# A change to a kernel

A Trainium2 kernel in raw Bass. Each change is traced through the code before it is run; then its result is given, and at the end why.

## The inputs

From the reference program:

~~~python
D_MODEL = 1024
BATCH = 1
SEQ = 256
DEPTH = 1
GRID_W = 64
EPS = 1e-6
GLA_HEADS = 4
GLA_DK = 64
GLA_DV = 128
GLA_RANK = 16
GLA_NORMALIZER = 16.0
GLA_CHUNK = 64
ATT_HEADS = 8
ATT_KV_HEADS = 2
ATT_DH = 64
Q_BLOCK = 128
ROPE_THETA = 10000.0
N_EXPERTS = 32
TOP_K = 4
D_FF = D_MODEL
SWIGLU_ALPHA = 1.702
SWIGLU_LIMIT = 7.0
EXPERT_BLOCK = 256
GLA_QK = GLA_HEADS * GLA_DK
GLA_V = GLA_HEADS * GLA_DV
ATT_Q = ATT_HEADS * ATT_DH
ATT_KV = ATT_KV_HEADS * ATT_DH
D_MIX = GLA_V + ATT_Q
IN_SPLITS = (GLA_QK, GLA_QK, GLA_V, GLA_V, GLA_RANK, GLA_RANK, ATT_Q, ATT_KV, ATT_KV)
D_IN = GLA_QK * 2 + GLA_V * 2 + GLA_RANK * 2 + ATT_Q + ATT_KV * 2
kernel_name = "hybrid_gla_axialgqa_moe_encoder"
_drawn_inputs = setup_inputs
def setup_inputs(seed: int = 0) -> dict:
    key = jax.random.key(seed)
    ks = jax.random.split(key, 20)
    f32 = jnp.float32
    L = DEPTH
    def nrm(k, shape, scale):
        return jax.random.normal(k, shape, f32) * scale
    def gain(k, shape):
        return 1.0 + 0.05 * jax.random.normal(k, shape, f32)
    return {
        "x": nrm(ks[0], (BATCH, SEQ, D_MODEL), 1.0),
        "mix_norm_g": gain(ks[1], (L, D_MODEL)),
        "w_in": nrm(ks[2], (L, D_MODEL, D_IN), D_MODEL ** -0.5),
        "w_gate_f": nrm(ks[3], (L, GLA_RANK, GLA_QK), GLA_RANK ** -0.5),
        "b_gate_f": nrm(ks[4], (L, GLA_QK), 0.1),
        "w_gate_b": nrm(ks[5], (L, GLA_RANK, GLA_QK), GLA_RANK ** -0.5),
        "b_gate_b": nrm(ks[6], (L, GLA_QK), 0.1),
        "gla_head_g": gain(ks[7], (L, GLA_DV)),
        "q_norm_g": gain(ks[8], (L, ATT_DH)),
        "k_norm_g": gain(ks[9], (L, ATT_DH)),
        "w_out": nrm(ks[10], (L, D_MIX, D_MODEL), D_MIX ** -0.5),
        "ffn_norm_g": gain(ks[11], (L, D_MODEL)),
        "w_router": nrm(ks[12], (L, D_MODEL, N_EXPERTS), D_MODEL ** -0.5),
        "b_router": nrm(ks[13], (L, N_EXPERTS), 0.01),
        "w1": nrm(ks[14], (L, N_EXPERTS, D_MODEL, 2 * D_FF), D_MODEL ** -0.5),
        "b1": nrm(ks[15], (L, N_EXPERTS, 2 * D_FF), 0.02),
        "w2": nrm(ks[16], (L, N_EXPERTS, D_FF, D_MODEL), D_FF ** -0.5),
        "b2": nrm(ks[17], (L, N_EXPERTS, D_MODEL), 0.02),
        "final_norm_g": gain(ks[18], (D_MODEL,)),
    }
def setup_inputs(seed=0):
    import zlib
    import numpy as np
    out = dict(_drawn_inputs(seed))
    spreads = {}
    factors = {'q_norm_g': 4.03, 'k_norm_g': 3.393, 'b1': 5.42, 'b2': 6.244}
    for name, (base, spread) in spreads.items():
        noise = np.random.default_rng([zlib.crc32(name.encode()), seed]).standard_normal(out[name].shape)
        drawn = base * np.exp(spread * noise) if base else spread * noise
        out[name] = __import__('jax').numpy.asarray(drawn.astype(out[name].dtype))
    for name, factor in factors.items():
        out[name] = (out[name] * factor).astype(out[name].dtype)
    return out
~~~

## The kernel

This version passes the check below. Parts that the changes do not touch are left out, as marked.

~~~python
from contextlib import ExitStack
import numpy as np
import concourse.bass as bass
from concourse import mybir
F32 = mybir.dt.float32
I32 = mybir.dt.int32
U32 = mybir.dt.uint32
BF16 = mybir.dt.bfloat16
ALU = mybir.AluOpType
ACT = mybir.ActivationFunctionType
AX = mybir.AxisListType
P = 128
SEQ = 256
TILES = SEQ // P
D = 1024
KD = D // P
# ... lines 17 to 21 left out
HEADS, KV_HEADS, DH = 8, 2, 64
ROPE_THETA = 10000.0
EXPERTS, TOP_K, FF = 32, 4, 1024
PARTS = 3
ALPHA, LIMIT = 1.702, 7.0
# ... lines 27 to 36 left out
CAP = 64
GROUPS = P // CAP
ROUNDS = SEQ // CAP
FG = FF // GROUPS
SUB = FG // P
SLOTS = 8
SLOT = 4096
B_ROWS = PARTS * EXPERTS
CONSTS = 4
LATE = 2
# ... lines 47 to 52 stand in the diff
W1_ROWS = SLOT // (2 * FF)
W2_ROWS = SLOT // D
W1_CHUNKS = KD // W1_ROWS
W2_CHUNKS = FF // (W2_ROWS * P)
PER_EXPERT = W1_CHUNKS + W2_CHUNKS
UNROLL = 4
PER_BODY = UNROLL * PER_EXPERT
PAIR = 2
WRITTEN = 2
BIAS_AT, RESIDUAL_AT = 5, 7
W1_RUN = PAIR * W1_ROWS
# ... lines 64 to 69 left out
def shape_constants():
    p = np.arange(P)
    ident = np.eye(P)
# ... lines 73 to 77 left out
    before = as_bf16_pairs(p[:, None] < p[None, :])
    ones = as_bf16_pairs(np.ones((P, P), bool))
    keep = np.tile((np.arange(2 * SEQ) % CHUNK != 0) * 1.0, (P, 1))
    half = DH // 4
# ... lines 82 to 92 left out
def encoder_layer(nc, x, w_in, w_out, w_router, w1, b1, w2, b2, gate_w, columns, rows, final_g,
                  c_keep, c_front, later, split, out):
    ctx = ExitStack()
    with ctx:
        def sb(name, shape, dt=F32):
            return ctx.enter_context(nc.sbuf_tensor(name, shape, dt))[tuple(slice(None) for _ in shape)]
        def sem(name):
            return ctx.enter_context(nc.semaphore(name))
# ... lines 101 to 104 left out
        ident, slots = ckeep[:, 0:P], ckeep[:, P:2 * P]
# ... lines 106 to 110 left out
        b2_sb = biases[B_ROWS:P, :]
# ... lines 112 to 116 left out
        stat = sb("stat", [P, 144])
# ... lines 118 to 189 left out
        gated = back(TILES, P)
        gatedT = back(TILES, P)
# ... lines 192 to 195 left out
        glu = back(FG)
        lin = back(FG)
        sig = back(FG)
        hidT = back(SUB, P)
        part0 = back(TILES * D // 2).bitcast(BF16).rearrange("p (t d) -> p t d", d=D)
        part_sb = back(TILES, P)
        gateT = part_sb.rearrange("p t c -> p (t c)")
        res = back(D // GROUPS)
        reuse = Carve(work, at_glu)
        left = reuse(TILES, D)
        assert back.at <= WORK
        b1_wide = tok.rearrange("p t d -> p (t d)")
        parts12 = tok.bitcast(BF16).rearrange("p t (i d) -> p t i d", i=PARTS - 1)
        parts = [[part0[:, t, :]] + [parts12[:, t, i, :] for i in range(PARTS - 1)] for t in range(TILES)]
# ... lines 210 to 234 stand in the diff
        MIX = (2, 5)
        VALUES, BACKWARD = 6, 7
        PARTS_BANK = (6, 0)
        block = ctx.enter_context(nc.Block())
        def slot_of(c):
            return (c - EARLY) % SLOTS
        def first_slot_of(c):
            return c % SLOTS
        def slot(s):
            return ring[:, s * SLOT:(s + 1) * SLOT]
        def halves(tile, i):
            n = W2_ROWS // GROUPS
            return tile.rearrange("p (m r) -> p m r", r=W2_ROWS)[:, :, i * n:(i + 1) * n]
        def by_row(chunk, width):
            return chunk.rearrange("p (r n) -> p r n", n=width)
        @block.sync
        def _(sp):
            sp.dma_start(h[:, 0, :], x[0:P, :]).then_inc(S.x0_in, 16)
            sp.dma_start(h[:, 1, :], x[P:SEQ, :]).then_inc(S.x1_in, 16)
            for k in range(KD):
                sp.dma_start(w_in_sb[:, k, :], w_in[k * P:(k + 1) * P, :]).then_inc(win_in[k], 16)
                if k == 5:
                    sp.dma_start(cfront, c_front).then_inc(S.const_in, 16)
                    sp.dma_start(row, rows).then_inc(S.const_in, 16)
                    sp.dma_start(wg[0:2 * RANK, :], gate_w).then_inc(S.const_in, 16)
                    sp.dma_start(ckeep[:, P:], c_keep[:, P:]).then_inc(S.const_in, 16)
                if k == 1:
                    for i in range(PARTS):
# ... lines 263 to 269 stand in the diff
                                 columns[r:P:W1_RUN, KD + u:2 * KD:W1_RUN],
                                 allow_slow_non_contiguous=True).then_inc(S.pairs_in, 16)
            for kv in range(KV_HEADS):
                sp.dma_start(w_out_att[kv * DH:(kv + 1) * DH, :, :],
                             w_out[GLA_V + kv * 4 * DH:GLA_V + (kv + 1) * 4 * DH, :].rearrange("(b p) n -> p b n", p=DH))\
                    .then_inc(S.w_out_att_in, 16)
            sp.dma_start(w_out_gla, w_out[0:GLA_V, :].rearrange("(k p) n -> p k n", p=P)).then_inc(S.w_out_gla_in, 16)
            def rows_of(e, r):
                if r < W1_CHUNKS:
                    return w1[e].rearrange("(c p r) n -> c p (r n)", p=P, r=W1_RUN)[r // PAIR]
                return w2[e].rearrange("(p r) n -> p (r n)", r=W2_RUN)
            def load(to, loaded, e, r):
                sp.dma_start(to, rows_of(e, r)[:, r % PAIR * SLOT:(r % PAIR + 1) * SLOT]).then_inc(loaded, 16)
            def load_pieces(to, e, r):
                for i in range(GROUPS):
                    n = SLOT // GROUPS
                    at = r % PAIR * SLOT + i * n
# ... lines 287 to 298 left out
            sp.wait_ge(S.ogla_ps, 1)
            for i in range(EARLY):
                load_early(i)
            sp.wait_ge(S.att_used, 1)
            first_ring(6)
            sp.wait_ge(S.h_ps, 2 * TILES)
            first_ring(7)
# ... lines 306 to 312 stand in the diff
            for c in range(PEELED, WRITTEN * PER_BODY):
                refill_first(c, slot_of(c), SLOTS)
            sp.wait_ge(S.extra_done, 1)
            rounds = sp.value_load(extra[0:1, 0:1], min_val=0, max_val=ROUNDS - 1)
            bodies = EXPERTS // UNROLL
            last = rounds * bodies + (bodies - 1)
            with sp.Fori(WRITTEN, last) as it:
                for u in range(0, PER_BODY, PAIR):
# ... lines 321 to 343 left out
        def _(pool):
# ... lines 345 to 351 left out
            def rsqrt(to, of, n):
                return pool.tensor_tensor(to, of, minus_half[:, 0:n], ALU.pow)
# ... lines 354 to 361 left out
            rsqrt(stat[:, 28:48], stat[:, 8:28], 20).then_inc(S.hrstd_done, 1)
            pool.wait_ge(S.const_in, 16 * CONSTS)
            pool.wait_ge(S.swish_done, TILES)
            sg8 = sg.rearrange("p t (h d) -> p (t h) d", d=DV)
            pool.tensor_tensor(sg8, sg8, head_g.rearrange("p (o d) -> p o d", o=1).broadcast_to([P, TILES * GLA_HEADS, DV]),
                               ALU.mult).then_inc(S.sg_done, 1)
# ... lines 368 to 383 stand in the diff
            act.wait_ge(S.x0_in, 16)
            nc.scalar.activation(rot.rearrange("p a b -> p (a b)")[:, 0:D], h[:, 0, :], ACT.Square,
                                 accum_out=stat[:, 0:1]).then_inc(S.sq_done, 1)
            act.wait_ge(S.col_in, 16)
            for k in (2, 3, 6, 7):
                act.wait_ge(S.xT_ps, k // 2 + 1)
                nc.scalar.activation(turned[:, k, :], bank[7][:, (k % 2) * SEQ:(k % 2 + 1) * SEQ], ACT.Copy,
                                     scale=mix_g[:, k:k + 1]).then_inc(S.xT_a, 1)
# ... lines 392 to 394 left out
            def query_out(t):
                nc.scalar.activation(raw[:, t, 0:ATT_Q].rearrange("p (b k d) -> p k b d", k=KV_HEADS, d=DH),
                                     bank[3 + t][:, :].rearrange("p (k b d) -> p k b d", k=KV_HEADS, d=DH), ACT.Copy,
                                     scale=stat[:, 4 + t:5 + t]).then_inc(S.raw_sb, 1)
            act.wait_ge(S.pass1, 2)
            query_out(0)
            for t in range(TILES):
                inv = stat[:, 4 + t:5 + t]
                nc.scalar.activation(raw[:, t, ATT_Q:QK], bank[0][:, t * SEQ:t * SEQ + ATT_KV], ACT.Copy,
                                     scale=inv).then_inc(S.raw_sb, 1)
                nc.scalar.activation(av[:, t, :], bank[0][:, t * SEQ + ATT_KV:(t + 1) * SEQ], ACT.Copy,
                                     scale=inv).then_inc(S.raw_sb, 1)
# ... lines 407 to 474 left out
            def square(t, nb):
                act.wait_ge(S.h_done, 2 * t + nb + 1)
                cols = slice(nb * 512, (nb + 1) * 512)
                nc.scalar.activation(left[:, t, cols], h[:, t, cols], ACT.Square,
                                     accum_out=stat[:, 8 + 2 * t + nb:9 + 2 * t + nb]).then_inc(S.hsq, 1)
            def turned_out(t, half, b):
                act.wait_ge(S.hT_ps, 2 * t + half + 1)
                nc.scalar.activation(hT[t][:, half * 4:half * 4 + 4, :],
                                     bank[b][:, :].rearrange("p (k t) -> p k t", t=P), ACT.Copy).then_inc(S.hT_a, 1)
            def router_parts(t):
                act.wait_ge(S.parts_ps, t + 1)
                nc.scalar.activation(part_sb[:, t, :], bank[PARTS_BANK[t]][:, 0:P], ACT.Copy).then_inc(S.part_sb_done, 1)
# ... lines 487 to 507 stand in the diff
                nc.scalar.activation(weight[:, t, :], logit[:, t, 0:EXPERTS], ACT.Exp, bias=stat[:, 6 + t:7 + t])\
                    .then_inc(S.wexp_done, 1)
            def expert(n):
                act.wait_ge(S.glu_ready, n + 1)
                nc.scalar.activation(sig, glu, ACT.Sigmoid, scale=ALPHA).then_inc(S.sig_ready, 1)
                act.wait_ge(S.hidT_ps, n + 1)
                nc.scalar.activation(hidT, bank[5][:, :].rearrange("p (s q) -> p s q", q=P), ACT.Copy)\
                    .then_inc(S.hidT_sb, 1)
                act.wait_ge(S.gatedT_ps, n + 1)
                nc.scalar.activation(gatedT, bank[7][:, 0:SEQ].rearrange("p (t q) -> p t q", q=P), ACT.Copy)\
# ... lines 518 to 524 stand in the diff
            rounds = act.value_load(extra[0:1, 0:1], min_val=0, max_val=ROUNDS - 1)
            with act.Fori(1, rounds * bodies + (bodies - 1)) as it:
                for q in range(UNROLL):
                    expert(it * UNROLL + q)
            final = rounds * EXPERTS + (EXPERTS - 1)
            for q in range(UNROLL - 1):
                expert(rounds * EXPERTS + (EXPERTS - UNROLL + q))
            for i in range(GROUPS):
                act.wait_ge(S.glu_ready, final + (i + 1))
                nc.scalar.activation(halves(sig, i), halves(glu, i), ACT.Sigmoid, scale=ALPHA).then_inc(S.sig_ready, 1)
                act.wait_ge(S.hidT_ps, final + (i + 1))
                nc.scalar.activation(hidT[:, 2 * i:2 * i + 2, :], bank[(6, 2)[i]][:, 0:SEQ].rearrange("p (r q) -> p r q", q=P), ACT.Copy)\
                    .then_inc(S.hidT_sb, 1)
            act.wait_ge(S.gatedT_ps, final + 1)
            nc.scalar.activation(gatedT, bank[7][:, 0:SEQ].rearrange("p (t q) -> p t q", q=P), ACT.Copy)\
                .then_inc(S.gatedT_sb, 1)
            act.wait_ge(S.chunk_used, (final + 1) * PER_EXPERT)
            nc.scalar.activation(res, bank[6][:, :], ACT.Copy).then_inc(S.res_ready, 1)
# ... lines 543 to 549 stand in the diff
            act.wait_ge(S.combined, rounds * (TILES * EXPERTS) + (TILES * (EXPERTS - 1) + 2))
# ... lines 551 to 557 stand in the diff
            act.dma_start(out[P:SEQ, 0:512], tok[:, 1, 0:512]).then_inc(S.stored, 16)
        @block.vector
        def _(dve):
            steps = [0]
            def step(ins):
                steps[0] += 1
                ins.then_inc(S.dve_step, 1)
                dve.wait_ge(S.dve_step, steps[0])
            def mean_eps(out_, in_, n):
                return nc.vector.tensor_scalar(out_, in_, 1.0 / n, EPS, ALU.mult, ALU.add)
# ... lines 568 to 602 left out
            for i, g in enumerate((q_g, k_g)):
                scale = DH ** -0.5 if i == 0 else 1.0
# ... lines 605 to 662 left out
            half = 2 * SEQ
# ... lines 664 to 795 left out
            def bias_select(n):
                nc.vector.tensor_scalar(sel, slots[0:B_ROWS, 0:CAP], 0.0, pick[0:B_ROWS, bass.ds(n, 1)], ALU.mult, ALU.add)\
                    .then_inc(S.sel_ready, 1)
            def add_h(t, nb):
                dve.wait_ge(S.h_ps, 2 * t + nb + 1)
                cols = slice(nb * 512, (nb + 1) * 512)
                nc.vector.tensor_tensor(h[:, t, cols], bank[Y[2 * t + nb]][:, :], h[:, t, cols], ALU.add).then_inc(S.h_done, 1)
            def turned_out(t, half, b):
                dve.wait_ge(S.hT_ps, 2 * t + half + 1)
                nc.vector.tensor_copy(hT[t][:, half * 4:half * 4 + 4, :],
                                      bank[b][:, :].rearrange("p (k t) -> p k t", t=P)).then_inc(S.hT_v, 1)
            def mean_square(t):
# ... lines 808 to 817 stand in the diff
                nc.vector.tensor_scalar(stat[:, 6 + t:7 + t], top[:, t, TOP_K:TOP_K + 1], -1.0, None, ALU.mult).then_inc(S.top_done, 1)
                step(nc.vector.match_replace(picked[:, t, :], top[:, t, :], logit[:, t, :], -SENTINEL))
# ... lines 820 to 834 stand in the diff
            dve.wait_ge(S.marks, 2)
            choose(0)
# ... lines 837 to 845 stand in the diff
                nc.vector.tensor_tensor(parts[1][2][:, cols], left[:, 1, cols], parts[1][1][:, cols], ALU.subtract)\
                    .then_inc(S.part2_t1, 1)
            left_over(0)
            def first_mask(t):
                dve.wait_ge(S.rank_ps, t + 1)
                step(nc.vector.scalar_tensor_tensor(rank_t[:, t, 0:EXPERTS], bank[(1, 7)[t]][:, 0:EXPERTS], 1.0, chosen[:, t, :],
                                                    ALU.add, ALU.mult))
                nc.vector.tensor_scalar(onehot[:, t, :], slots[:, 0:CAP], rank_t[:, t, 0:1], None, ALU.is_equal)\
# ... lines 854 to 879 left out
            def gather_mask(n):
                for t in range(TILES):
                    last = nc.vector.tensor_scalar(onehot[:, t, :], slots[:, 0:CAP], rank_t[:, t, bass.ds(n, 1)], None,
                                                   ALU.is_equal)
                last.then_inc(S.onehot_ready, 1)
            def gathered_out(n):
                dve.wait_ge(S.gathered, n + 1)
                nc.vector.tensor_tensor(xg.rearrange("p (k c) -> p k c", c=CAP), bank[6][:, :].rearrange("p (k c) -> p k c", c=CAP),
                                        ffn_pairs.rearrange("p (k o) -> p k o", o=1).broadcast_to([P, KD, CAP]), ALU.mult)\
                    .then_inc(S.xg_ready, 1)
            def half_out(half, b):
                n = KD // 2
                dve.wait_ge((S.half_gathered, S.gathered)[half], 1)
                nc.vector.tensor_tensor(xg.rearrange("p (k c) -> p k c", c=CAP)[:, half * n:(half + 1) * n, :],
# ... lines 894 to 905 stand in the diff
                nc.vector.tensor_scalar(glu, bank[2][:, :], LIMIT, None, ALU.min).then_inc(S.glu_ready, 1)
                nc.vector.tensor_scalar(lin, bank[5][:, :], LIMIT, -LIMIT, ALU.min, ALU.max).then_inc(S.dve_step, 1)
                dve.wait_ge(S.dve_step, n * 2 + (base + 1))
                nc.vector.scalar_tensor_tensor(lin, lin, 1.0, glu, ALU.add, ALU.mult).then_inc(S.dve_step, 1)
                dve.wait_ge(S.dve_step, n * 2 + (base + 2))
                dve.wait_ge(S.sig_ready, n + 1)
                nc.vector.tensor_tensor(lin, lin, sig, ALU.mult).then_inc(S.hid_ready, 1)
                gathered_out(n + 1)
                bias_select(n + 1)
# ... lines 915 to 918 left out
            left_over(1)
            last_part(1)
            tables()
            half_out(1, 6)
# ... lines 923 to 930 stand in the diff
            rounds = dve.value_load(extra[0:1, 0:1], min_val=0, max_val=ROUNDS - 1)
            with dve.Fori(1, rounds * bodies + (bodies - 1)) as it:
                for q in range(UNROLL):
                    expert(it * UNROLL + q)
            final = rounds * EXPERTS + (EXPERTS - 1)
            for q in range(UNROLL - 1):
                expert(rounds * EXPERTS + (EXPERTS - UNROLL + q))
            dve.wait_ge(S.gatedT_ps, final)
# ... lines 939 to 943 left out
            for i in range(GROUPS):
                lin_i = halves(lin, i)
# ... lines 946 to 948 left out
                nc.vector.scalar_tensor_tensor(lin_i, lin_i, 1.0, halves(glu, i), ALU.add, ALU.mult).then_inc(S.dve_step, 1)
                dve.wait_ge(S.dve_step, final * 2 + (base + 2 * i + 2))
                dve.wait_ge(S.sig_ready, final + (i + 1))
                nc.vector.tensor_tensor(lin_i, lin_i, halves(sig, i), ALU.mult).then_inc(S.hid_ready, 1)
            def gained(t, nb):
                cols = slice(nb * 512, (nb + 1) * 512)
                nc.vector.tensor_tensor(tok[:, t, cols], bank[Y[2 * t + nb]][:, :], fin_g[:, cols], ALU.mult).then_inc(S.y_gained, 1)
            def mean_y(t):
# ... lines 957 to 976 stand in the diff
        @block.tensor
        def _(pe):
            mm = nc.tensor.matmul
            def warm(n):
                for _ in range(n):
                    mm(bank[0][:, 0:P], ones, ones, start=True, stop=True)
            pe.wait_ge(S.marks, 1)
# ... lines 984 to 1258 left out
            mm(bank[7][:, 0:EXPERTS], before_b, chosen[:, 1, :], start=False, stop=True).then_inc(S.rank_ps, 1)
            mm(bank[4][:, 0:EXPERTS], ones_b, chosen[:, 1, :], start=False, stop=True).then_inc(S.count_ps, 1)
            def turn_gates():
                pe.wait_ge(S.tables_done, 1)
                for t in range(TILES):
                    last = nc.tensor.transpose(bank[7][:, t * P:(t + 1) * P], gate_t[:, t, 0:P], ident)
                last.then_inc(S.gateT_ps, 1)
            def add_row(i):
# ... lines 1267 to 1273 stand in the diff
                c, r = divmod(k, W1_ROWS)
                return parts[t][i].rearrange("p (c m r) -> p c m r", m=P, r=W1_RUN)[:, c // PAIR, :, c % PAIR * W1_ROWS + r]
            def first_gather(half, t):
                if half == 0 and t == 0:
                    keep_busy(4)
# ... lines 1279 to 1287 stand in the diff
                                  skip_group_check=True)
                if t == 1:
                    last.then_inc((S.half_gathered, S.gathered)[half], 1)
            def gather(n):
                pe.wait_ge(S.onehot_ready, n + 1)
                pe.wait_ge(S.xg_ready, n)
                if not isinstance(n, int) or n >= 2:
                    pe.wait_ge(S.res_ready, n - 1)
                for k in range(KD):
                    for i in range(PARTS):
                        for t in range(TILES):
                            last = mm(bank[6][:, k * CAP:(k + 1) * CAP], rows_of(t, i, k), onehot[:, t, :],
                                      start=i == 0 and t == 0, stop=i == PARTS - 1 and t == TILES - 1)
                last.then_inc(S.gathered, 1)
            def add_h(i):
                t, nb = divmod(i, 2)
                mm(bank[Y[i]][:, :], ident, h[:, t, nb * 512:(nb + 1) * 512], start=False, stop=False, skip_group_check=True)
            def combine(i, start=False, stop=False):
                t, j = divmod(i, 2)
                last = mm(bank[Y[i]][:, :], gatedT[j * CAP:(j + 1) * CAP, t, :], res[j * CAP:(j + 1) * CAP, :],
                          start=start, stop=stop, skip_group_check=True)
                if j == 1:
                    last.then_inc(S.combined, 1)
            def nth_in_body(u):
                return (u + SLOTS - EARLY) // SLOTS + (1 if slot_of(u) >= SLOTS - EARLY else 0)
            def loaded(q, r, it, final_body):
# ... lines 1314 to 1319 stand in the diff
                    if c < EARLY_AT + EARLY:
                        pe.wait_ge(early_in[c - EARLY_AT], 16)
                        return early[c - EARLY_AT]
                    pe.wait_ge(slot_in[slot_of(c)], ((c - EARLY) // SLOTS + 1) * 16)
                    return slot(slot_of(c))
                s = slot_of(u)
                if final_body:
                    singles = (WRITTEN * PER_BODY - 1 - EARLY - s) // SLOTS + 1
                    pe.wait_ge(slot_in[s], (singles + nth_in_body(u)) * 16)
                elif r % PAIR == 0:
                    pe.wait_ge(pair_in[s // PAIR], (it * LOADS_PER_BODY + (nth_in_body(u) - WRITTEN * LOADS_PER_BODY)) * 16)
                return slot(s)
            def slot_for(q, r):
                return slot(slot_of(q * PER_EXPERT + r))
            def last_hidden(n, q):
                def turn(i):
                    pe.wait_ge(S.hid_ready, n + (i + 1))
                    apart = lin.rearrange("p (m r) -> p m r", r=W2_ROWS)
                    for r in range(2):
                        last = nc.tensor.transpose(bank[(6, 2)[i]][:, r * P:(r + 1) * P], apart[:, :, 2 * i + r], ident)
                    last.then_inc(S.hidT_ps, 1)
                def second_layer(s, r):
                    chunk = by_row(slot_for(q, W1_CHUNKS + s), D)
# ... lines 1343 to 1352 left out
                turn(0)
                for s in range(W2_CHUNKS):
                    for r in range(W2_ROWS):
                        if r % 2 == 0:
                            pe.wait_ge(piece_in[FINE.index(W1_CHUNKS + s) * GROUPS + r // 2], 16)
                            pe.wait_ge(S.hidT_sb, n + (1 if s == 0 and r == 0 else 2))
                        if s == 0 and r == 1:
# ... lines 1360 to 1365 stand in the diff
                else:
                    start_hidden(n)
                    pe.wait_ge(S.xg_ready, n + 1)
                for c in range(W1_CHUNKS):
                    if first and c == W1_CHUNKS // 2:
                        pe.wait_ge(S.xg_ready, 1)
                    fine = final and c in FINE
                    chunk = by_row(slot_for(q, c) if fine else loaded(q, c, it, final_body), 2 * FF)
                    for r in range(W1_ROWS):
                        k = c * W1_ROWS + r
                        if fine:
                            pe.wait_ge(piece_in[FINE.index(c) * GROUPS + r], 16)
                        for j in range(GROUPS):
                            for g in range(2):
# ... lines 1380 to 1385 stand in the diff
                    if first and c == 1:
# ... lines 1387 to 1400 stand in the diff
                pe.wait_ge(S.hid_ready, n + 1)
                apart = lin.rearrange("p (m r) -> p m r", r=W2_ROWS)
                for r in range(W2_ROWS):
# ... lines 1404 to 1413 stand in the diff
                pe.wait_ge(S.hidT_sb, n + 1)
                pe.wait_ge(S.xg_ready, n + 2)
                for s in range(W2_CHUNKS):
                    chunk = by_row(loaded(q, W1_CHUNKS + s, it, final_body), D)
                    for r in range(W2_ROWS):
                        for j in range(GROUPS):
                            last = mm(bank[6][j * CAP:(j + 1) * CAP, :], hidT[:, r, s * CAP:(s + 1) * CAP],
# ... lines 1421 to 1482 left out
~~~

## The check

Each version is built for the chip and then run in the instruction-level simulator with its race detector on. The run must end, and the outputs must be finite and agree with the reference within bounds. A version can fail by a data race, a semaphore race, a deadlock, NaN or inf, wrong values, a read of memory that it has not written, or a refusal by the build. The simulator fills memory that was never written with NaN and refuses most reads of bytes that still belong to an earlier tile.

## Change 1, to the kernel above

~~~diff
--- before.py
+++ after.py
@@ -47,6 +47,7 @@
 SENTINEL = 3e38
 WORK = 14080
 EARLY = 2
+HALVED = 2
 EARLY_AT = 25
 FINE = (3, 4, 5)
 PEELED = EARLY_AT + EARLY + SLOTS
@@ -210,25 +211,27 @@
         hT = [turned[:, :, 0:P], tok[:, 1, :].rearrange("p (k t) -> p k t", t=P)]
         ffn_pairs = sb("ffn_pairs", [P, KD])
         bank = [ctx.enter_context(nc.psum_tensor(f"bank{i}", [P, 512], F32))[:, :] for i in range(8)]
-        names = """x0_in x1_in ident_done col_in const_in late_in w_out_att_in w_out_gla_in fin_g_in b1_in b2_in pairs_in stored
+        names = """x0_in x1_in ident_done col_in const_in late_in w_out_att_in w_out_gla_in fin_g_in b1_in pairs_in stored
             sq_done var_done rstd_done xT_ps xT_v xT_a diag_done rms_ps rms_sb pass1 pass2 pass3
             zg_tok zgT_ps zg_sb gqk_sb raw_sb raw_sq hvar_done hrstd_done rope_done wr_done
             gates_ps gates_sb gabs gln arg_done exp_done gla_ready kk_done
             gv_sb gr_sb gr_sig swish_done sg_done qkT_ps qkT_sb
             score_ps nmax_done prob_done prob_normed probT_ps probT_a probT_v attT_ps attT_sb att_used
             backward_ps mix_ps mix_a mix_done ogla_ps ogla_sq ogla_var ogla_rstd ogla_sb
-            glaT_ps glaT_v glaT_a h_ps h_done hsq var2 rstd2 hT_ps hT_v hT_a
-            part0_t0 left_t0 part1_t0 part2_t0 part0_t1 left_t1 part1_t1 part2_t1
+            glaT_ps glaT_v glaT_a h_ps h_done hsq hT_ps hT_v hT_a
+            part12_t0 part0 left_done part1_t1 part2_t1
             parts_ps part_sb_done logit_ps top_done wexp_done chosen_done rank_ps count_ps tables_done gateT_ps gateT_sb extra_done
             onehot_ready onehot_first half_gathered half_xg gathered xg_ready glu_ready sig_ready hid_ready combined
             gated_ready gatedT_ps gatedT_sb hidT_ps hidT_sb res_ready chunk_used
-            y_gained ysq ysum var3 fin_a fin_v
-            dve_step pool_step b1_split marks sel_ready""".split()
+            y_gained ysum fin_a fin_v
+            dve_step pool_step b1_split marks sel_ready
+            lead_glu lead_sig lead_hid lead_hidT_ps lead_hidT_sb row_used""".split()
         S = type("Semaphores", (), {n: sem(n) for n in names})
         win_in = [sem(f"win_in{k}") for k in range(KD)]
         slot_in = [sem(f"slot_in{s}") for s in range(SLOTS)]
         pair_in = [sem(f"pair_in{s}") for s in range(SLOTS // PAIR)]
         piece_in = [sem(f"piece_in{i}") for i in range(GROUPS * len(FINE))]
+        half_in = [sem(f"half_in{i}") for i in range(HALVED)]
         early_in = [sem(f"early_in{s}") for s in range(EARLY)]
         Y = (0, 1, 3, 4)
         PAIR_BANKS = ((0, 1), (3, 4))
@@ -263,7 +266,7 @@
                         sp.dma_start(b1_wide[i * EXPERTS:(i + 1) * EXPERTS, :], b1).then_inc(S.b1_in, 16)
             sp.dma_start(later_sb, later).then_inc(S.late_in, 16)
             sp.dma_start(wr_sb, w_router.rearrange("p (k e) -> p k e", e=EXPERTS)).then_inc(S.late_in, 16)
-            sp.dma_start(b2_sb, b2).then_inc(S.b2_in, 16)
+            sp.dma_start(b2_sb, b2).then_inc(S.pairs_in, 16)
             for u in range(W1_RUN):
                 for r in range(W1_RUN):
                     sp.dma_start(ffn_pairs[u * P // W1_RUN:(u + 1) * P // W1_RUN, r:KD:W1_RUN],
@@ -306,7 +309,19 @@
             def refill_first(c, s, behind):
                 sp.wait_ge(S.chunk_used, c - behind + 1)
                 load(slot(s), slot_in[s], c // PER_EXPERT, c % PER_EXPERT)
-            for c in range(SLOTS, EARLY_AT):
+            for c in range(SLOTS, SLOTS + HALVED):
+                e, rr = divmod(c, PER_EXPERT)
+                s = first_slot_of(c)
+                n = SLOT // W1_ROWS
+                for i in range(W1_ROWS):
+                    at = rr % PAIR * SLOT + i * n
+                    if i < W1_ROWS - 1:
+                        sp.wait_ge(S.row_used, c - SLOTS + 1)
+                    else:
+                        sp.wait_ge(S.chunk_used, c - SLOTS + 1)
+                    sp.dma_start(slot(s)[:, i * n:(i + 1) * n], rows_of(e, rr)[:, at:at + n])\
+                        .then_inc((half_in[c - SLOTS], slot_in[s])[i], 16)
+            for c in range(SLOTS + HALVED, EARLY_AT):
                 refill_first(c, first_slot_of(c), SLOTS)
             for c in range(EARLY_AT + EARLY, PEELED):
                 refill_first(c, slot_of(c), SLOTS + EARLY)
@@ -368,16 +383,16 @@
             pool.wait_ge(S.ogla_var, 1)
             rsqrt(stat[:, 56:64], stat[:, 48:56], 8).then_inc(S.ogla_rstd, 1)
             for t in range(TILES):
-                pool.wait_ge(S.var2, t + 1)
-                rsqrt(stat[:, 4 + t:5 + t], stat[:, 2 + t:3 + t], 1).then_inc(S.rstd2, 1)
+                pool.wait_ge(S.var_done, TILES + t + 1)
+                rsqrt(stat[:, 4 + t:5 + t], stat[:, 2 + t:3 + t], 1).then_inc(S.rstd_done, 1)
                 if t == 0:
-                    pool.wait_ge(S.left_t0, 1)
-                    pool.tensor_copy(parts[0][1], left[:, 0, :]).then_inc(S.part1_t0, 1)
-                    pool.wait_ge(S.part1_t0, 1)
-                    pool.tensor_tensor(parts[0][2], left[:, 0, :], parts[0][1], ALU.subtract).then_inc(S.part2_t0, 1)
-            for t in range(TILES):
-                pool.wait_ge(S.var3, t + 1)
-                rsqrt(stat[:, 4 + t:5 + t], stat[:, 2 + t:3 + t], 1).then_inc(S.rstd2, 1)
+                    pool.wait_ge(S.left_done, 1)
+                    pool.tensor_copy(parts[0][1], left[:, 0, :]).then_inc(S.part12_t0, 1)
+                    pool.wait_ge(S.part12_t0, 1)
+                    pool.tensor_tensor(parts[0][2], left[:, 0, :], parts[0][1], ALU.subtract).then_inc(S.part12_t0, 1)
+            for t in range(TILES):
+                pool.wait_ge(S.var_done, 2 * TILES + t + 1)
+                rsqrt(stat[:, 4 + t:5 + t], stat[:, 2 + t:3 + t], 1).then_inc(S.rstd_done, 1)
         @block.scalar
         def _(act):
             act.dma_start(col, columns).then_inc(S.col_in, 16)
@@ -487,21 +502,21 @@
             square(0, 0)
             square(0, 1)
             turned_out(0, 1, 1)
-            act.wait_ge(S.rstd2, 1)
-            nc.scalar.activation(parts[0][0], h[:, 0, :], ACT.Copy, scale=stat[:, 4:5]).then_inc(S.part0_t0, 1)
+            act.wait_ge(S.rstd_done, TILES + 1)
+            nc.scalar.activation(parts[0][0], h[:, 0, :], ACT.Copy, scale=stat[:, 4:5]).then_inc(S.part0, 1)
             square(1, 0)
             turned_out(1, 0, 7)
             router_parts(0)
             square(1, 1)
             router_parts(1)
-            act.wait_ge(S.rstd2, 2)
+            act.wait_ge(S.rstd_done, 2 * TILES)
             for nb in range(2):
                 cols = slice(nb * 512, (nb + 1) * 512)
-                nc.scalar.activation(parts[1][0][:, cols], h[:, 1, cols], ACT.Copy, scale=stat[:, 5:6]).then_inc(S.part0_t1, 1)
+                nc.scalar.activation(parts[1][0][:, cols], h[:, 1, cols], ACT.Copy, scale=stat[:, 5:6]).then_inc(S.part0, 1)
             act.wait_ge(S.parts_ps, 2)
             for nb in range(2):
                 cols = slice(nb * 512, (nb + 1) * 512)
-                act.wait_ge(S.left_t1, nb + 1)
+                act.wait_ge(S.left_done, nb + 2)
                 nc.scalar.activation(parts[1][1][:, cols], left[:, 1, cols], ACT.Copy).then_inc(S.part1_t1, 1)
             for t in range(TILES):
                 act.wait_ge(S.top_done, t + 1)
@@ -518,7 +533,22 @@
                     .then_inc(S.gatedT_sb, 1)
                 act.wait_ge(S.chunk_used, (n + 1) * PER_EXPERT)
                 nc.scalar.activation(res, bank[6][:, :], ACT.Copy).then_inc(S.res_ready, 1)
-            for n in range(UNROLL):
+            def turned_half(i):
+                act.wait_ge((S.lead_hidT_ps, S.hidT_ps)[i], 1)
+                nc.scalar.activation(hidT[:, 2 * i:2 * i + 2, :],
+                                     (bank[7][:, SEQ:2 * SEQ], bank[2][:, 0:SEQ])[i].rearrange("p (r q) -> p r q", q=P),
+                                     ACT.Copy).then_inc((S.lead_hidT_sb, S.hidT_sb)[i], 1)
+            act.wait_ge(S.lead_glu, 1)
+            nc.scalar.activation(halves(sig, 0), halves(glu, 0), ACT.Sigmoid, scale=ALPHA).then_inc(S.lead_sig, 1)
+            act.wait_ge(S.gatedT_ps, 1)
+            nc.scalar.activation(gatedT, bank[7][:, 0:SEQ].rearrange("p (t q) -> p t q", q=P), ACT.Copy).then_inc(S.gatedT_sb, 1)
+            act.wait_ge(S.glu_ready, 1)
+            nc.scalar.activation(halves(sig, 1), halves(glu, 1), ACT.Sigmoid, scale=ALPHA).then_inc(S.sig_ready, 1)
+            turned_half(0)
+            turned_half(1)
+            act.wait_ge(S.chunk_used, PER_EXPERT)
+            nc.scalar.activation(res, bank[6][:, :], ACT.Copy).then_inc(S.res_ready, 1)
+            for n in range(1, UNROLL):
                 expert(n)
             bodies = EXPERTS // UNROLL
             act.wait_ge(S.extra_done, 1)
@@ -543,7 +573,7 @@
             def square_y(i):
                 t, nb = divmod(i, 2)
                 nc.scalar.activation(left[:, t, nb * 512:(nb + 1) * 512], bank[Y[i]][:, :], ACT.Square,
-                                     accum_out=stat[:, 8 + i:9 + i]).then_inc(S.ysq, 1)
+                                     accum_out=stat[:, 8 + i:9 + i]).then_inc(S.hsq, 1)
             act.wait_ge(S.combined, rounds * (TILES * EXPERTS) + (TILES * (EXPERTS - 1) + 1))
             square_y(0)
             square_y(1)
@@ -551,7 +581,7 @@
             square_y(2)
             square_y(3)
             for t in range(TILES):
-                act.wait_ge(S.rstd2, TILES + t + 1)
+                act.wait_ge(S.rstd_done, 2 * TILES + t + 1)
                 act.wait_ge(S.y_gained, t + 1)
                 nc.scalar.activation(tok[:, t, 0:512], tok[:, t, 0:512], ACT.Copy, scale=stat[:, 4 + t:5 + t]).then_inc(S.fin_a, 1)
             act.wait_ge(S.fin_a, TILES)
@@ -808,10 +838,10 @@
                 dve.wait_ge(S.hsq, 2 * t + 2)
                 step(mean_eps(stat[:, t:t + 1], stat[:, 8 + 2 * t:9 + 2 * t], D))
                 nc.vector.scalar_tensor_tensor(stat[:, 2 + t:3 + t], stat[:, 9 + 2 * t:10 + 2 * t], 1.0 / D, stat[:, t:t + 1],
-                                               ALU.mult, ALU.add).then_inc(S.var2, 1)
+                                               ALU.mult, ALU.add).then_inc(S.var_done, 1)
             def choose(t):
                 dve.wait_ge(S.logit_ps, t + 1)
-                dve.wait_ge(S.rstd2, t + 1)
+                dve.wait_ge(S.rstd_done, TILES + t + 1)
                 step(nc.vector.scalar_tensor_tensor(logit[:, t, 0:EXPERTS], bank[PARTS_BANK[t]][:, SEQ:SEQ + EXPERTS],
                                                     stat[:, 4 + t:5 + t], router_b, ALU.mult, ALU.add))
                 step(nc.vector.max(top[:, t, :], logit[:, t, :]))
@@ -820,15 +850,15 @@
                 nc.vector.tensor_scalar(chosen[:, t, :], picked[:, t, 0:EXPERTS], -SENTINEL, None, ALU.is_equal)\
                     .then_inc(S.chosen_done, 1)
             bias_select(0)
-            dve.wait_ge(S.pairs_in, 16 * W1_RUN * W1_RUN)
+            dve.wait_ge(S.pairs_in, 16 * (W1_RUN * W1_RUN + 1))
             add_h(0, 0)
             add_h(0, 1)
             mean_square(0)
             add_h(1, 0)
             turned_out(0, 0, 0)
-            dve.wait_ge(S.part0_t0, 1)
+            dve.wait_ge(S.part0, 1)
             nc.vector.scalar_tensor_tensor(left[:, 0, :], h[:, 0, :], stat[:, 4:5], parts[0][0], ALU.mult, ALU.subtract)\
-                .then_inc(S.left_t0, 1)
+                .then_inc(S.left_done, 1)
             add_h(1, 1)
             turned_out(1, 1, 4)
             mean_square(1)
@@ -837,9 +867,9 @@
             choose(1)
             def left_over(nb):
                 cols = slice(nb * 512, (nb + 1) * 512)
-                dve.wait_ge(S.part0_t1, nb + 1)
+                dve.wait_ge(S.part0, nb + 2)
                 nc.vector.scalar_tensor_tensor(left[:, 1, cols], h[:, 1, cols], stat[:, 5:6], parts[1][0][:, cols],
-                                               ALU.mult, ALU.subtract).then_inc(S.left_t1, 1)
+                                               ALU.mult, ALU.subtract).then_inc(S.left_done, 1)
             def last_part(nb):
                 cols = slice(nb * 512, (nb + 1) * 512)
                 dve.wait_ge(S.part1_t1, nb + 1)
@@ -894,12 +924,14 @@
                                         bank[b][:, half * n * CAP:(half + 1) * n * CAP].rearrange("p (k c) -> p k c", c=CAP),
                                         ffn_pairs[:, half * n:(half + 1) * n].rearrange("p (k o) -> p k o", o=1)
                                         .broadcast_to([P, n, CAP]), ALU.mult).then_inc((S.half_xg, S.xg_ready)[half], 1)
-            def expert(n):
-                dve.wait_ge(S.gatedT_ps, n)
+            def gated_out(n):
                 for t in range(TILES):
                     last = nc.vector.tensor_scalar(gated[:, t, :], slots, rank_t[:, t, bass.ds(n, 1)],
                                                    gate_t[:, t, bass.ds(n, 1)], ALU.is_equal, ALU.mult)
                 last.then_inc(S.gated_ready, 1)
+            def expert(n):
+                dve.wait_ge(S.gatedT_ps, n)
+                gated_out(n)
                 dve.wait_ge(S.gathered, n + 1)
                 gather_mask(n + 1)
                 dve.wait_ge(S.chunk_used, n * PER_EXPERT + W1_CHUNKS)
@@ -923,8 +955,22 @@
             later_rounds()
             dve.wait_ge(S.gateT_ps, 1)
             nc.vector.tensor_copy(gateT[B_ROWS:P, :], bank[7][B_ROWS:P, 0:SEQ]).then_inc(S.gateT_sb, 1)
-            base = steps[0]
-            for n in range(UNROLL):
+            gated_out(0)
+            dve.wait_ge(S.gathered, 1)
+            gather_mask(1)
+            dve.wait_ge(S.chunk_used, W1_CHUNKS)
+            for i in range(GROUPS):
+                glu_i, lin_i, sig_i = (halves(v, i) for v in (glu, lin, sig))
+                nc.vector.tensor_scalar(glu_i, halves(bank[2][:, :], i), LIMIT, None, ALU.min).then_inc((S.lead_glu, S.glu_ready)[i], 1)
+                step(nc.vector.tensor_scalar(lin_i, halves(bank[5][:, :], i), LIMIT, -LIMIT, ALU.min, ALU.max))
+                if i == 1:
+                    gathered_out(1)
+                step(nc.vector.scalar_tensor_tensor(lin_i, lin_i, 1.0, glu_i, ALU.add, ALU.mult))
+                dve.wait_ge((S.lead_sig, S.sig_ready)[i], 1)
+                nc.vector.tensor_tensor(lin_i, lin_i, sig_i, ALU.mult).then_inc((S.lead_hid, S.hid_ready)[i], 1)
+            bias_select(1)
+            base = steps[0] - 2
+            for n in range(1, UNROLL):
                 expert(n)
             bodies = EXPERTS // UNROLL
             dve.wait_ge(S.extra_done, 1)
@@ -957,20 +1003,20 @@
                 nc.vector.tensor_tensor(stat[:, t:t + 1], stat[:, 8 + 2 * t:9 + 2 * t], stat[:, 9 + 2 * t:10 + 2 * t], ALU.add)\
                     .then_inc(S.ysum, 1)
                 dve.wait_ge(S.ysum, t + 1)
-                mean_eps(stat[:, 2 + t:3 + t], stat[:, t:t + 1], D).then_inc(S.var3, 1)
+                mean_eps(stat[:, 2 + t:3 + t], stat[:, t:t + 1], D).then_inc(S.var_done, 1)
             def scaled(t):
-                dve.wait_ge(S.rstd2, TILES + t + 1)
+                dve.wait_ge(S.rstd_done, 2 * TILES + t + 1)
                 nc.vector.scalar_tensor_tensor(tok[:, t, 512:D], bank[Y[2 * t + 1]][:, :], stat[:, 4 + t:5 + t], fin_g[:, 512:D],
                                                ALU.mult, ALU.mult).then_inc(S.fin_v, 1)
             dve.wait_ge(S.fin_g_in, 16)
             dve.wait_ge(S.combined, rounds * (TILES * EXPERTS) + (TILES * (EXPERTS - 1) + 1))
-            dve.wait_ge(S.ysq, 1)
+            dve.wait_ge(S.hsq, 2 * TILES + 1)
             gained(0, 0)
-            dve.wait_ge(S.ysq, 2)
+            dve.wait_ge(S.hsq, 2 * TILES + 2)
             mean_y(0)
-            dve.wait_ge(S.ysq, 3)
+            dve.wait_ge(S.hsq, 2 * TILES + 3)
             gained(1, 0)
-            dve.wait_ge(S.ysq, 4)
+            dve.wait_ge(S.hsq, 2 * TILES + 4)
             mean_y(1)
             scaled(0)
             scaled(1)
@@ -1267,7 +1313,7 @@
                 t, nb = divmod(i, 2)
                 if i == 0:
                     pe.wait_ge(S.gateT_sb, 1)
-                    pe.wait_ge(S.b2_in, 16)
+                    pe.wait_ge(S.pairs_in, 16 * (W1_RUN * W1_RUN + 1))
                 mm(bank[Y[i]][:, :], gateT[B_ROWS:P, t * P:(t + 1) * P], b2_sb[:, nb * 512:(nb + 1) * 512],
                    start=False, stop=False, skip_group_check=True)
             def rows_of(t, i, k):
@@ -1279,9 +1325,9 @@
                 pe.wait_ge((S.onehot_first, S.onehot_ready)[t], 1)
                 for i in range(PARTS):
                     if t == 1:
-                        pe.wait_ge((S.part0_t1, S.part1_t1, S.part2_t1)[i], half + 1)
+                        pe.wait_ge(*((S.part0, half + 2), (S.part1_t1, half + 1), (S.part2_t1, half + 1))[i])
                     elif half == 0:
-                        pe.wait_ge((S.part0_t0, S.part1_t0, S.part2_t0)[i], 1)
+                        pe.wait_ge(*((S.part0, 1), (S.part12_t0, 1), (S.part12_t0, 2))[i])
                     for k in range(half * KD // 2, (half + 1) * KD // 2):
                         last = mm(bank[(3, 6)[half]][:, k * CAP:(k + 1) * CAP], rows_of(t, i, k), onehot[:, t, :],
                                   start=t == 0 and i == 0 and k % 4 == 0, stop=t == TILES - 1 and i == PARTS - 1,
@@ -1314,6 +1360,8 @@
                 u = q * PER_EXPERT + r
                 if isinstance(it, int):
                     c = it * PER_BODY + u
+                    if SLOTS <= c < SLOTS + HALVED:
+                        pe.wait_ge(half_in[c - SLOTS], 16)
                     if c < EARLY_AT:
                         pe.wait_ge(slot_in[first_slot_of(c)], (c // SLOTS + 1) * 16)
                         return slot(first_slot_of(c))
@@ -1360,6 +1408,35 @@
                             turn(1)
                         last = second_layer(s, r)
                     last.then_inc(S.chunk_used, 1)
+            def first_hidden():
+                def turn(i):
+                    pe.wait_ge((S.lead_hid, S.hid_ready)[i], 1)
+                    apart = lin.rearrange("p (m r) -> p m r", r=W2_ROWS)
+                    for r in range(2):
+                        to = (bank[7][:, SEQ:2 * SEQ], bank[2][:, 0:SEQ])[i][:, r * P:(r + 1) * P]
+                        last = nc.tensor.transpose(to, apart[:, :, 2 * i + r], ident)
+                    last.then_inc((S.lead_hidT_ps, S.hidT_ps)[i], 1)
+                pe.wait_ge(S.gated_ready, 1)
+                pe.wait_ge(S.gateT_sb, 1)
+                for t in range(TILES):
+                    last = nc.tensor.transpose(bank[7][:, t * P:(t + 1) * P], gated[:, t, :], ident)
+                last.then_inc(S.gatedT_ps, 1)
+                gather(1)
+                turn(0)
+                pe.wait_ge(S.xg_ready, 2)
+                pe.wait_ge(S.lead_hidT_sb, 1)
+                for s in range(W2_CHUNKS):
+                    chunk = by_row(loaded(0, W1_CHUNKS + s, 0, False), D)
+                    for r in range(W2_ROWS):
+                        if s == 0 and r == 1:
+                            turn(1)
+                        if s == 0 and r == 2:
+                            pe.wait_ge(S.hidT_sb, 1)
+                        for j in range(GROUPS):
+                            last = mm(bank[6][j * CAP:(j + 1) * CAP, :], hidT[:, r, s * CAP:(s + 1) * CAP],
+                                      chunk[:, r, j * 512:(j + 1) * 512], start=s == 0 and r == 0,
+                                      stop=s == W2_CHUNKS - 1 and r == W2_ROWS - 1, skip_group_check=True)
+                    last.then_inc(S.chunk_used, 1)
             def expert(n, q, it, first=False, second=False, rows=None, final=False, final_body=False):
                 if first:
                     pe.wait_ge(S.half_xg, 1)
@@ -1380,6 +1457,8 @@
                                 last = mm(bank[(2, 5)[g]][j * CAP:(j + 1) * CAP, :], xg[:, k * CAP:(k + 1) * CAP],
                                           of_group(chunk[:, r, :], g, j), start=False, stop=k == KD - 1,
                                           skip_group_check=True)
+                        if first and c < HALVED and r < W1_ROWS - 1:
+                            last.then_inc(S.row_used, 1)
                     last.then_inc(S.chunk_used, 1)
                     if first and c == 0:
                         first_gather(1, 1)
@@ -1387,14 +1466,16 @@
                         turn_gates()
                     if rows:
                         rows(c)
+                if first:
+                    first_hidden()
+                    return
                 if not final:
                     gather(n + 1)
-                if not first:
-                    pe.wait_ge(S.res_ready, n)
-                    if second:
-                        pe.wait_ge(S.extra_done, 1)
-                    for i in range(4):
-                        combine(i, start=second)
+                pe.wait_ge(S.res_ready, n)
+                if second:
+                    pe.wait_ge(S.extra_done, 1)
+                for i in range(4):
+                    combine(i, start=second)
                 if final:
                     last_hidden(n, q)
                     return
@@ -1404,10 +1485,7 @@
                     last = nc.tensor.transpose(bank[5][:, r * P:(r + 1) * P], apart[:, :, r], ident)
                 last.then_inc(S.hidT_ps, 1)
                 pe.wait_ge(S.gated_ready, n + 1)
-                if first:
-                    pe.wait_ge(S.gateT_sb, 1)
-                else:
-                    pe.wait_ge(S.gatedT_sb, n)
+                pe.wait_ge(S.gatedT_sb, n)
                 for t in range(TILES):
                     last = nc.tensor.transpose(bank[7][:, t * P:(t + 1) * P], gated[:, t, :], ident)
                 last.then_inc(S.gatedT_ps, 1)
~~~

### Trace

1. Hunks in order.
   - HALVED=2 is added.
   - Semaphores are merged: var2/var3 into var_done, rstd2 into rstd_done, ysq into hsq, b2_in into pairs_in, part0_*/left_* into part0/left_done, part1_t0/part2_t0 into part12_t0. Five lead_*, row_used and half_in are new.
   - SP: chunks 8 and 9 load in two row pieces.
   - Pool: waits are renumbered.
   - ACT: part0/left counts change, and expert 0 is written out in halves, reading banks 7, 2 and 6.
   - DVE: var_done/rstd_done counts, gated_out, a halved expert 0 on banks 2 and 5, and base = steps-2.
   - PE: merged waits, a half_in wait, first_hidden using banks 7, 6 and 2, row_used, and an early return for the first expert.

2. Semaphore total. Eleven names leave (b2_in, var2, rstd2, four _t0, part0_t1, left_t1, ysq, var3). The new ones are part12_t0, part0, left_done, five lead_*, row_used and two half_in, also eleven. The total is unchanged.

3. Merged counts. hsq: square gives 1 to 4 and square_y gives 5 to 8, all on ACT. DVE waits for 5, 6, 7, 8. part0 reaches 1 for tile 0, then 2 and 3; readers wait for 1, `nb + 2` and `half + 2`. left_done has the same shape on DVE. part12_t0 goes 1, 2 on Pool. var_done and rstd_done assume two earlier increments per name; those lines are left out, but the two tiles and `TILES + t + 1` fit together. The later increments stay on DVE and Pool respectively.

4. pairs_in. W1_RUN = 2*2 = 4, so 16 pair DMAs plus b2 make 17, or 272. Both printed waits ask for the full `16 * (W1_RUN * W1_RUN + 1)` = 272. No partial count can satisfy them.

5. Can a half load overwrite a live row? For c=8, slot 0, i=0 writes columns 0:2048 after row_used >= 1, which fires after the r=0 matmuls of chunk 0. i=1 writes 2048:4096 after chunk_used >= 1. For c=9 both counts are 2. Source: c=8 gives e=1, rr=2, at=0 and 2048; c=9 gives rr=3, at=4096 and 6144. PE waits `half_in[c - SLOTS]` at 16 and slot_in at 32, so both halves have landed. c=16 returns to slot 0 behind chunk_used >= 9, after PE has used c=8. Closed.

6. dve_step. Let S0 be the step count before. The halved expert makes four steps, so S0+4, and base = S0+2. Expert 1 waits for 2+base+1 = S0+5, its own first increment. Correct.

7. Could expert 0 deadlock? DVE: gated_out(0), gather_mask(1) (onehot_ready 2), then half 0 gives lead_glu; ACT gives lead_sig; DVE gives lead_hid. PE: gatedT, gather(1) (needs onehot_ready 2, xg_ready 1), turn(0). DVE half 1: glu_ready, lin, gathered_out(1) needs gathered 2, which PE issues before turn(0). ACT gives sig_ready after gatedT_ps and before turned_half(0). PE turn(1) waits hid_ready. Every wait has a producer that can proceed.

8. SBUF in first_hidden. hidT rows 0,1 are read after lead_hidT_sb; rows 2,3 after hidT_sb at r == 2. Within DVE each stt waits for its step, and the multiply follows another step wait and the sigmoid. gated is rewritten after gatedT_ps >= 1; xg after gathered 2, which follows the first-layer reads. left overlays glu, lin, sig and hidT, but PE consumed every part before chunk_used reached 4. Closed.

9. Banks 6, 2 and 5. gather(1) rewrites bank 6 after xg_ready 1, i.e. after half_out(1, 6) read it. The second layer starts on bank 6 after xg_ready 2. turn(1) writes bank 2 after hid_ready 1, later than both DVE half reads. ACT's read of bank 2 ends before hidT_sb 1, which PE awaits before expert 1. The bank 5 reads also precede hid_ready.

10. Bank 7. PE transposes gated into `bank[7][:, t * P:(t + 1) * P]`, raising gatedT_ps. ACT then does `nc.scalar.activation(gatedT, bank[7][:, 0:SEQ]...)`. Meanwhile PE goes on to gather(1), then turn(0), which writes `bank[7][:, SEQ:2 * SEQ]`. The bytes differ (columns 0:256 and 256:512), but the bank and all four quadrants are the same. Is ACT's read finished by then?

11. Waits before turn(0): onehot_ready 2 and xg_ready 1 in gather(1), both DVE increments made with no regard to ACT's copy; then lead_hid 1. That increment follows lead_sig, which ACT raises before its gatedT copy. gatedT_sb is not awaited in first_hidden; expert 1 awaits it much later. sig_ready does follow the copy on ACT, but reaches PE only through hid_ready in turn(1). No chain orders the copy before turn(0).

12. Does it overlap in time? The copy starts after the half sigmoid; DVE still has a multiply to do after lead_sig, and PE has 48 gather matmuls. The copy of 256 elements probably ends first, but that is timing, not order. The Trainium skill's PSUM page says a TensorE write with a ScalarE read in one bank and quadrant collides even at disjoint columns, and that guarding must go by bank and quadrant. The rest of the code keeps that discipline: DVE waits hsq before gained reads the same Y bank that ACT read.

13. Bank 7 afterwards: expert 1 writes it after gatedT_sb 1 and after lead_hidT_sb, so later use is ordered.

14. Weighing: the counts, slots, steps and waits agree. The one open place is the ACT read of bank 7 columns 0:256 against PE's turn(0) write in the same bank. A detector that judges by order would report it on every schedule; one that judges only by overlap would probably let it through. The forecast is a data race as a PSUM bank conflict, with moderate confidence.

Verdict before the run: it fails with a data race (chance of passing: 42 in 100).

### Result

The version failed with a data race.

~~~text
PsumBankConflict: PSUM bank conflict (core 0): PE WRITE(bank7) and the earlier Activation READ(bank7) both use PSUM bank 7, partitions 0-31, and nothing orders them: the earlier instruction is Activation instruction #71 and engine PE is only synchronized with Activation instructions through #70.
Prior Instruction I-602 : ACT Activation wait:S[gatedT_ps]>=1 out=[dt.float32@work_set+944:[[14080, 128], [1, 256]]] in=[dt.float32@bank7_set:[[512, 128], [1, 256]], 0, 1, 0] func=ActivationFunctionType.Copy  update:S[gatedT_sb]++1
Current Instruction I-2337 :  PE Matmult wait:S[lead_hid]>=1 out=[dt.float32@bank7_set+256:[[512, 128], [1, 128]]] in=[dt.float32@ckeep_set:[[516, 128], [1, 128]], dt.float32@work_set+10752:[[14080, 128], [4, 128]]] start_tensor_calc=True stop_tensor_calc=True is_transpose=True tile_size=(128, 128) tile_position=(0, 0) 
~~~

## Trying a fix

Steps 10 and 11 found this fault. Activation #71 (I-602) is the gatedT copy from bank7 that raises gatedT_sb; PE's I-2337 is turn(0) writing bank7+256 on lead_hid alone. Activation #70, which PE does know, is the half sigmoid. PE must await gatedT_sb 1.

~~~diff
--- before.py
+++ after.py
@@ -1423,4 +1423,5 @@
                 last.then_inc(S.gatedT_ps, 1)
                 gather(1)
+                pe.wait_ge(S.gatedT_sb, 1)
                 turn(0)
                 pe.wait_ge(S.xg_ready, 2)
~~~

The copy's own increment now reaches PE before turn(0) touches bank 7. The wait cannot block: the copy needs only lead_glu and gatedT_ps 1, and PE has raised gatedT_ps and fed DVE before waiting. The next gatedT_sb increment needs gatedT_ps 2, which comes after the wait. Banks 2, 5 and 6 look ordered by hid_ready, xg_ready and hidT_sb. What remains is a second fault in left-out lines or in the merged semaphores. Chance of passing: 88 in 100.

The patched version passed the check.

The run confirms that PE, made to wait for `gatedT_sb` 1, is ordered behind the copy, and the check reported no second fault behind the first on the paths that this run executed; the patched version was not run on a chip. The patch cures the fault. It gives up the overlap of that copy with `turn(0)` and keeps the rest of the change. The wait did not deadlock, as forecast, and the printed code shows no other place to mend.

## Why change 1 failed

The deciding rule, from the Trainium skill's PSUM page, is that accesses of two engines must be ordered per bank and quadrant; different columns of one bank do not help.

Before the change, expert 0's hidden transposes went to bank 5, and the next printed write to bank 7, by expert 1, waited for `gatedT_sb`.

The fault is real on a chip: the page reports `PSUM_COLLISION` and wrong read data when such accesses overlap.

The trace in hindsight. The trace's forecast was right. Step 11 decided it, because it followed each wait between the raising of `gatedT_ps` and `turn(0)` back to its producer and did not stop at the differing columns.

These recounts hold: eleven semaphores out and eleven in, 17 DMAs giving 272, `half_in` at 16 with `slot_in` at 32, S0+5 for expert 1's first `dve_step` wait, and 8*3*2 = 48 gather matmuls.

Step 3 leaned on left-out lines for the first two increments of `var_done` and `rstd_done`. Step 12 guessed that the copy "probably ends first"; that timing was not measured.

The result settles the doubt in step 14: the checker judges by order. The patched version passes, which supports the closures in steps 2 to 9 and 13.

To carry over. When a change moves a PE write into the free columns of a PSUM bank that ACT may still be reading in the same quadrant, check that PE waits, directly or through another engine, for an increment made by that read or by a later ACT compute instruction or drain. A chain through DVE that starts at an earlier ACT instruction does not order it.
